# Placement of the Vector engine's wait on the `combined` semaphore in the MoE item loop

A Trainium2 kernel in raw Bass, reviewed for correctness before it was run.

## The reference

~~~python
import math
import jax, jax.numpy as jnp
from jax import lax
import numpy as np
D_MODEL = 1024
BATCH = 1
SEQ = 256
DEPTH = 2
CHUNK = 64
HEAD_DIM = 64
N_HEADS = D_MODEL // HEAD_DIM
N_SB_HEADS = N_HEADS // 2
N_RET_HEADS = N_HEADS - N_SB_HEADS
D_SB = N_SB_HEADS * HEAD_DIM
D_RET = N_RET_HEADS * HEAD_DIM
D_IN_EVEN = 3 * D_SB + 4 * D_RET
SB_BLOCK = 128
N_C_HEADS = N_HEADS
LEFT_CHUNKS = 8
BAND = (LEFT_CHUNKS + 1) * CHUNK
MAX_REL = 4 * CHUNK
D_FF_DENSE = 256 * (-(-(8 * D_MODEL // 3) // 256))
D_FF_EXPERT = 7 * D_MODEL // 2
N_EXPERTS = 8
TOP_K = 2
ROPE_BASE = 10000.0
LN_EPS = 1e-5
N_EVEN = (DEPTH + 1) // 2
N_ODD = DEPTH // 2
DEEPNORM_ALPHA = (2 * DEPTH) ** 0.25
DEEPNORM_BETA = (8 * DEPTH) ** -0.25
kernel_name = "hybrid_stickbreak_retention_chunkattn_moe"
def layer_norm(x, g, b):
    xf = x.astype(jnp.float32)
    mu = jnp.mean(xf, axis=-1, keepdims=True)
    var = jnp.mean(jnp.square(xf - mu), axis=-1, keepdims=True)
    return ((xf - mu) * lax.rsqrt(var + LN_EPS) * g + b).astype(x.dtype)
def rotary(x, pos):
    half = HEAD_DIM // 2
    inv_freq = ROPE_BASE ** (-jnp.arange(half, dtype=jnp.float32) / half)
    ang = pos.astype(jnp.float32)[:, None] * inv_freq[None, :]
    cos = jnp.cos(ang)[None, :, None, :]
    sin = jnp.sin(ang)[None, :, None, :]
    x1, x2 = x[..., :half], x[..., half:]
    return jnp.concatenate([x1 * cos - x2 * sin, x1 * sin + x2 * cos], axis=-1)
def stick_breaking(q, k, v):
    S = q.shape[2]
    scale = HEAD_DIM ** -0.5
    outs = []
    for blk in range(S // SB_BLOCK):
        t0 = blk * SB_BLOCK
        t1 = t0 + SB_BLOCK
        z = jnp.einsum('bhqd,bhkd->bhqk', q[:, :, t0:t1], k[:, :, :t1]) * scale
        valid = jnp.arange(t1)[None, :] < (t0 + jnp.arange(SB_BLOCK))[:, None]
        log_1m = jnp.where(valid, jax.nn.log_sigmoid(-z), 0.0)
        suffix = lax.cumsum(log_1m, axis=3, reverse=True) - log_1m
        w = jnp.where(valid, jnp.exp(jax.nn.log_sigmoid(z) + suffix), 0.0)
        outs.append(jnp.einsum('bhqk,bhkd->bhqd', w, v[:, :, :t1]))
    return jnp.concatenate(outs, axis=2)
def retention(q, k, v):
    B, S, H, d = q.shape
    n_chunks = S // CHUNK
    gamma = 1.0 - 2.0 ** (-5.0 - jnp.arange(H, dtype=jnp.float32))
    log_g = jnp.log(gamma)
    i = jnp.arange(CHUNK, dtype=jnp.float32)
    diff = i[:, None] - i[None, :]
    decay_in = jnp.where(diff >= 0, jnp.exp(log_g[:, None, None] * jnp.maximum(diff, 0.0)), 0.0)
    decay_q = jnp.exp(log_g[:, None] * (i + 1.0))[..., None]
    decay_k = jnp.exp(log_g[:, None] * (CHUNK - 1.0 - i))[..., None]
    decay_c = jnp.exp(log_g * CHUNK)[:, None, None]
    def to_chunks(t):
        return t.reshape(B, n_chunks, CHUNK, H, d).transpose(1, 0, 3, 2, 4)
    def step(state, inp):
        qc, kc, vc = inp
        inner = jnp.einsum('bhid,bhjd->bhij', qc, kc) * decay_in
        out = (jnp.einsum('bhij,bhjd->bhid', inner, vc)
               + jnp.einsum('bhid,bhde->bhie', qc, state) * decay_q)
        state = state * decay_c + jnp.einsum('bhjd,bhje->bhde', kc * decay_k, vc)
        return state, out
    state0 = jnp.zeros((B, H, d, d), jnp.float32)
    _, o = lax.scan(step, state0, (to_chunks(q), to_chunks(k), to_chunks(v)))
    return o.transpose(1, 0, 3, 2, 4).reshape(B, S, H, d)
def chunk_attention(q, k, v, bias_table):
    B, S, H, d = q.shape
    n_chunks = S // CHUNK
    pad = LEFT_CHUNKS * CHUNK
    scale = HEAD_DIM ** -0.5
    k_pad = jnp.pad(k, ((0, 0), (pad, 0), (0, 0), (0, 0)))
    v_pad = jnp.pad(v, ((0, 0), (pad, 0), (0, 0), (0, 0)))
    rel = jnp.arange(CHUNK)[:, None] + pad - jnp.arange(BAND)[None, :]
    rel_idx = jnp.clip(rel, -MAX_REL, MAX_REL) + MAX_REL
    bias = bias_table[:, rel_idx].astype(jnp.float32)
    def one_chunk(c):
        start = c * CHUNK
        q_c = lax.dynamic_slice_in_dim(q, start, CHUNK, axis=1)
        k_b = lax.dynamic_slice_in_dim(k_pad, start, BAND, axis=1)
        v_b = lax.dynamic_slice_in_dim(v_pad, start, BAND, axis=1)
        s = jnp.einsum('bqhd,bkhd->bhqk', q_c, k_b).astype(jnp.float32) * scale + bias
        key_pos = start - pad + jnp.arange(BAND)
        s = jnp.where((key_pos >= 0)[None, None, None, :], s, -jnp.inf)
        p = jax.nn.softmax(s, axis=-1)
        return jnp.einsum('bhqk,bkhd->bqhd', p.astype(v.dtype), v_b)
    o = lax.map(one_chunk, jnp.arange(n_chunks))
    return o.transpose(1, 0, 2, 3, 4).reshape(B, S, H * d)
def even_mixer(x, w_in, ret_gn_g, w_out):
    B, S, _ = x.shape
    h = x @ w_in
    splits = [D_SB, 2 * D_SB, 3 * D_SB, 3 * D_SB + D_RET, 3 * D_SB + 2 * D_RET, 3 * D_SB + 3 * D_RET]
    q_sb, k_sb, v_sb, q_r, k_r, v_r, g_r = jnp.split(h, splits, axis=-1)
    def sb_heads(t):
        return t.reshape(B, S, N_SB_HEADS, HEAD_DIM).transpose(0, 2, 1, 3).astype(jnp.float32)
    o_sb = stick_breaking(sb_heads(q_sb), sb_heads(k_sb), sb_heads(v_sb))
    o_sb = o_sb.transpose(0, 2, 1, 3).reshape(B, S, D_SB)
    def ret_heads(t):
        return t.reshape(B, S, N_RET_HEADS, HEAD_DIM).astype(jnp.float32)
    pos = jnp.arange(S)
    qr = rotary(ret_heads(q_r), pos) * HEAD_DIM ** -0.5
    kr = rotary(ret_heads(k_r), pos)
    o_r = retention(qr, kr, ret_heads(v_r))
    mu = jnp.mean(o_r, axis=-1, keepdims=True)
    var = jnp.mean(jnp.square(o_r - mu), axis=-1, keepdims=True)
    o_r = ((o_r - mu) * lax.rsqrt(var + LN_EPS)).reshape(B, S, D_RET) * ret_gn_g
    o_r = jax.nn.silu(g_r.astype(jnp.float32)) * o_r
    o = jnp.concatenate([o_sb, o_r], axis=-1).astype(x.dtype)
    return o @ w_out
def odd_mixer(x, w_qkv, rel_bias, w_out):
    B, S, _ = x.shape
    q, k, v = jnp.split(x @ w_qkv, 3, axis=-1)
    shp = (B, S, N_C_HEADS, HEAD_DIM)
    o = chunk_attention(q.reshape(shp), k.reshape(shp), v.reshape(shp), rel_bias)
    return o.astype(x.dtype) @ w_out
def swiglu(x, w_gate, w_up, w_down):
    return (jax.nn.silu(x @ w_gate) * (x @ w_up)) @ w_down
def moe_swiglu(x, w_router, b_router, w_gate, w_up, w_down):
    B, S, D = x.shape
    xt = x.reshape(B * S, D)
    logits = xt.astype(jnp.float32) @ w_router.astype(jnp.float32) + b_router.astype(jnp.float32)
    top_val, top_idx = lax.top_k(logits, TOP_K)
    gates = jax.nn.softmax(top_val, axis=-1)
    combine = jnp.sum(jax.nn.one_hot(top_idx, N_EXPERTS, dtype=jnp.float32) * gates[..., None], axis=1)
    y = jnp.zeros((B * S, D), jnp.float32)
    for e in range(N_EXPERTS):
        h = jax.nn.silu(xt @ w_gate[e]) * (xt @ w_up[e])
        y = y + combine[:, e:e + 1] * (h @ w_down[e]).astype(jnp.float32)
    return y.astype(x.dtype).reshape(B, S, D)
def setup_inputs(seed: int = 0) -> dict:
    key = jax.random.key(seed)
    ks = jax.random.split(key, 24)
    def nrm(k, shape, scale):
        return jax.random.normal(k, shape, jnp.float32) * scale
    d = D_MODEL
    beta = DEEPNORM_BETA
    return {
        'x': nrm(ks[0], (BATCH, SEQ, d), 1.0),
        'even_ln1_g': 1.0 + nrm(ks[1], (N_EVEN, d), 0.02),
        'even_ln1_b': nrm(ks[2], (N_EVEN, d), 0.02),
        'even_w_in': nrm(ks[3], (N_EVEN, d, D_IN_EVEN), d ** -0.5),
        'even_ret_gn_g': 1.0 + nrm(ks[4], (N_EVEN, D_RET), 0.02),
        'even_w_out': nrm(ks[5], (N_EVEN, d, d), d ** -0.5 * beta),
        'even_ln2_g': 1.0 + nrm(ks[6], (N_EVEN, d), 0.02),
        'even_ln2_b': nrm(ks[7], (N_EVEN, d), 0.02),
        'even_w_gate': nrm(ks[8], (N_EVEN, d, D_FF_DENSE), d ** -0.5),
        'even_w_up': nrm(ks[9], (N_EVEN, d, D_FF_DENSE), d ** -0.5),
        'even_w_down': nrm(ks[10], (N_EVEN, D_FF_DENSE, d), D_FF_DENSE ** -0.5 * beta),
        'odd_ln1_g': 1.0 + nrm(ks[11], (N_ODD, d), 0.02),
        'odd_ln1_b': nrm(ks[12], (N_ODD, d), 0.02),
        'odd_w_qkv': nrm(ks[13], (N_ODD, d, 3 * d), d ** -0.5),
        'odd_rel_bias': nrm(ks[14], (N_ODD, N_C_HEADS, 2 * MAX_REL + 1), 0.5),
        'odd_w_out': nrm(ks[15], (N_ODD, d, d), d ** -0.5 * beta),
        'odd_ln2_g': 1.0 + nrm(ks[16], (N_ODD, d), 0.02),
        'odd_ln2_b': nrm(ks[17], (N_ODD, d), 0.02),
        'odd_w_router': nrm(ks[18], (N_ODD, d, N_EXPERTS), d ** -0.5),
        'odd_b_router': nrm(ks[19], (N_ODD, N_EXPERTS), 0.01),
        'odd_w_gate': nrm(ks[20], (N_ODD, N_EXPERTS, d, D_FF_EXPERT), d ** -0.5),
        'odd_w_up': nrm(ks[21], (N_ODD, N_EXPERTS, d, D_FF_EXPERT), d ** -0.5),
        'odd_w_down': nrm(ks[22], (N_ODD, N_EXPERTS, D_FF_EXPERT, d), D_FF_EXPERT ** -0.5 * beta),
    }
def reference(x, even_ln1_g, even_ln1_b, even_w_in, even_ret_gn_g, even_w_out,
              even_ln2_g, even_ln2_b, even_w_gate, even_w_up, even_w_down,
              odd_ln1_g, odd_ln1_b, odd_w_qkv, odd_rel_bias, odd_w_out,
              odd_ln2_g, odd_ln2_b, odd_w_router, odd_b_router,
              odd_w_gate, odd_w_up, odd_w_down):
    alpha = DEEPNORM_ALPHA
    for layer in range(DEPTH):
        i = layer // 2
        if layer % 2 == 0:
            mix = even_mixer(x, even_w_in[i], even_ret_gn_g[i], even_w_out[i])
            x = layer_norm(alpha * x + mix, even_ln1_g[i], even_ln1_b[i])
            ffn = swiglu(x, even_w_gate[i], even_w_up[i], even_w_down[i])
            x = layer_norm(alpha * x + ffn, even_ln2_g[i], even_ln2_b[i])
        else:
            mix = odd_mixer(x, odd_w_qkv[i], odd_rel_bias[i], odd_w_out[i])
            x = layer_norm(alpha * x + mix, odd_ln1_g[i], odd_ln1_b[i])
            ffn = moe_swiglu(x, odd_w_router[i], odd_b_router[i],
                             odd_w_gate[i], odd_w_up[i], odd_w_down[i])
            x = layer_norm(alpha * x + ffn, odd_ln2_g[i], odd_ln2_b[i])
    return x
_drawn_inputs = setup_inputs
def setup_inputs(seed=0):
    import zlib
    import numpy as np
    out = dict(_drawn_inputs(seed))
    spreads = {}
    factors = {'even_ret_gn_g': 20.936, 'odd_ln2_g': 8.153, 'odd_ln2_b': 8.214, 'odd_b_router': 6.632}
    for name, (base, spread) in spreads.items():
        noise = np.random.default_rng([zlib.crc32(name.encode()), seed]).standard_normal(out[name].shape)
        drawn = base * np.exp(spread * noise) if base else spread * noise
        out[name] = __import__('jax').numpy.asarray(drawn.astype(out[name].dtype))
    for name, factor in factors.items():
        out[name] = (out[name] * factor).astype(out[name].dtype)
    return out
~~~

## The kernel before

This version passed the check below.

Parts that the change does not touch are left out, as marked.

~~~python
from contextlib import ExitStack
import concourse.bass as bass
import numpy as np
from concourse import mybir
F32 = mybir.dt.float32
F32R = mybir.dt.float32r
I32 = mybir.dt.int32
ALU = mybir.AluOpType
ACT = mybir.ActivationFunctionType
AX = mybir.AxisListType.X
P = 128
D = 1024
T = 256
TT = T // P
KC = D // P
HD = 64
CHUNK = 64
N_SB = 8
N_RET = 8
N_C = 16
F_DENSE = 2816
F_EXP = 3584
N_EXP = 8
MAX_REL = 256
ALPHA = 4.0 ** 0.25
EPS = 1e-5
UC = 2048
RAW = 6
SPLIT = 3
MASKED = -1e30
IN_BLOCKS = 7
OUT_UNITS = 4
FF_BLOCKS = F_DENSE // 256
DOWN_UNITS = F_DENSE // 256
QKV_BLOCKS = 6
U_IN = 0
U_OUT = U_IN + 2 * IN_BLOCKS
U_FF = U_OUT + OUT_UNITS
U_DOWN = U_FF + 2 * FF_BLOCKS
U_QKV = U_DOWN + DOWN_UNITS
U_OUT2 = U_QKV + 2 * QKV_BLOCKS
U_MOE = U_OUT2 + OUT_UNITS
E_BLOCKS = F_EXP // 512
ITEM_UNITS = 6 * E_BLOCKS
MAX_SECOND = (2 * T) // (P + 1)
# ... lines 46 to 53 left out
def trunk_kernel(nc, x, xT, ln_g, ln_b, w_in, gn_g, w_out, w_gate, w_up, w_down, w_qkv, bias_win,
                 w_out2, w_router, b_router, e_gate, e_up, e_down, tables, consts, out):
    ctx = ExitStack()
    with ctx:
        def sem(name):
            return ctx.enter_context(nc.semaphore(name))
        def sb(stack, name, shape, dt=F32):
            return stack.enter_context(nc.sbuf_tensor(name, shape, dt))
# ... lines 62 to 139 left out
        ps = ctx.enter_context(nc.psum_tensor("ps", [P, 8, 512], F32))
# ... lines 141 to 233 left out
        scattered = sem("scattered")
        combined = sem("combined")
        stored = sem("stored")
        dense = []
# ... lines 238 to 366 left out
        def _(pe):
# ... lines 368 to 607 left out
            def run_item(item):
# ... lines 609 to 680 left out
                for t in range(TT):
                    for h in range(2):
# ... lines 683 to 687 left out
                        m.then_inc(scattered, 1)
                pe.wait_ge(combined, item * 4 + 4)
            with pe.Fori(0, N_EXP) as item:
                run_item(item)
# ... lines 692 to 879 left out
        def _(dve):
# ... lines 881 to 904 left out
            def heads(v):
                return v.rearrange("p (h d) -> p h d", d=HD)
            def per_head(v):
                return v.unsqueeze(2).broadcast_to((P, N_RET, HD))
            dve.wait_ge(ret_pv, 4)
            for t in range(TT):
                dve.tensor_reduce(gn_s[:, 0, t, :], heads(bank(6 + t)), AX, ALU.add).then_inc(gn_step, 1)
                dve.wait_ge(gn_step, 2 * t + 1)
                dve.scalar_tensor_tensor(out=heads(ret_o[:, t, :]), in0=per_head(gn_s[:, 0, t, :]),
                                         scalar=-1.0 / HD, in1=heads(bank(6 + t)), op0=ALU.mult,
                                         op1=ALU.add).then_inc(gn_step, 1)
            for t in range(TT):
                dve.wait_ge(gn_sq, t + 1)
                dve.tensor_reduce(gn_s[:, 1, t, :], heads(ret_sq[:, t, :]), AX, ALU.add).then_inc(gn_step, 1)
            dve.wait_ge(aux_landed[3], 16)
            n = 4 + TT
            for t in range(TT):
                dve.wait_ge(gn_std, t + 1)
                dve.reciprocal(gn_s[:, 0, t, :], gn_s[:, 2, t, :]).then_inc(gn_step, 1)
                n += 1
                dve.wait_ge(gn_step, n)
                dve.tensor_tensor(heads(ret_o[:, t, :]), heads(ret_o[:, t, :]), per_head(gn_s[:, 0, t, :]),
                                  ALU.mult).then_inc(gn_step, 1)
                n += 1
                dve.wait_ge(gn_step, n)
                dve.tensor_tensor(ret_o[:, t, :], ret_o[:, t, :], gn_row, ALU.mult).then_inc(gn_step, 1)
                n += 1
                dve.wait_ge(gn_step, n)
                dve.tensor_tensor(ret_o[:, t, :], ret_o[:, t, :], tokm[:, t, 4, :], ALU.mult).then_inc(ret_out, 1)
            for j in range(2):
                dve.wait_ge(oT_hi_ready, 4 + j + 1)
                c = slice(4 + 2 * j, 6 + 2 * j)
                rest(oT_lo[:, c, :].rearrange("p a t -> p (a t)"), bank(j),
                     oT_hi[:, c, :].rearrange("p a t -> p (a t)"), oT_lo_ready)
            for k in range(OUT_UNITS):
                rest_unit(U_OUT + k + SPLIT)
            def norm(n, branch):
                if branch:
                    dve.wait_ge(branch_done[n], 1)
                    for t in range(TT):
                        for h in range(2):
                            s = x_tok[:, t, h * 512:(h + 1) * 512]
                            if n == 0 and t == 0 and h == 0:
                                dve.wait_ge(aux_landed[0], 16)
                            dve.scalar_tensor_tensor(out=s, in0=s, scalar=ALPHA, in1=bank(4 + 2 * t + h),
                                                     op0=ALU.mult, op1=ALU.add).then_inc(ln_res, 1)
                    dve.wait_ge(ln_res, 4 * (n + 1))
                k = 4 * n
                for t in range(TT):
                    dve.tensor_reduce(small[:, 1 + t:2 + t], x_tok[:, t, :], AX, ALU.add).then_inc(ln_sum, 1)
                for t in range(TT):
                    dve.wait_ge(ln_sum, TT * n + t + 1)
                    dve.tensor_scalar(small[:, 4 + t:5 + t], small[:, 1 + t:2 + t], -1.0 / D, None,
                                      ALU.mult).then_inc(ln_step, 1)
                for t in range(TT):
                    dve.wait_ge(ln_std, TT * n + t + 1)
                    dve.reciprocal(small[:, 10 + t:11 + t], small[:, 8 + t:9 + t]).then_inc(ln_step, 1)
                dve.wait_ge(aux_landed[2], 32 * (n + 1))
                for t in range(TT):
                    dve.wait_ge(ln_step, k + 2 + t + 1)
                    dve.tensor_scalar(x_tok[:, t, :], x_tok[:, t, :], small[:, 4 + t:5 + t], small[:, 10 + t:11 + t],
                                      ALU.add, ALU.mult).then_inc(ln_sc, 1)
                    dve.wait_ge(ln_sc, 2 * (TT * n + t) + 1)
                    dve.tensor_tensor(x_tok[:, t, :], x_tok[:, t, :], norm_gb[:, 0, :], ALU.mult).then_inc(ln_sc, 1)
                    dve.wait_ge(ln_sc, 2 * (TT * n + t) + 2)
                    dve.tensor_tensor(x_tok[:, t, :], x_tok[:, t, :], norm_gb[:, 1, :], ALU.add).then_inc(ln_done, 1)
            def split_xT(n):
                for j in range(4):
                    dve.wait_ge(xT_hi_ready, 4 * (n + 1) + j + 1)
                    c = slice(2 * j, 2 * j + 2)
                    rest(xT_lo[:, c, :].rearrange("p a t -> p (a t)"), bank(j),
                         xT_hi[:, c, :].rearrange("p a t -> p (a t)"), xT_lo_ready)
            norm(0, True)
            split_xT(0)
            def ff_lo(b):
                dve.wait_ge(hT_hi_ready, b + 1)
                c = slice(2 * b, 2 * b + 2)
                rest(hT_lo[:, c, :].rearrange("p a t -> p (a t)"), ff_h[:, b % 2, :],
                     hT_hi[:, c, :].rearrange("p a t -> p (a t)"), hT_lo_ready)
            for b in range(FF_BLOCKS):
                rest_unit(U_FF + 2 * b + SPLIT)
                if b >= 1:
                    ff_lo(b - 1)
                dve.wait_ge(ff_silu, b + 1)
                dve.wait_ge(ff_done, 2 * b + 2)
                dve.tensor_tensor(ff_h[:, b % 2, :], ff_g[:, b % 2, :], bank(2 * (b % 2) + 1),
                                  ALU.mult).then_inc(ff_prod, 1)
                rest_unit(U_FF + 2 * b + 1 + SPLIT)
            ff_lo(FF_BLOCKS - 1)
            for k in range(DOWN_UNITS):
                rest_unit(U_DOWN + k + SPLIT)
            norm(1, True)
            split_xT(1)
            for u in range(U_QKV, U_OUT2):
                rest_unit(u + SPLIT)
            def c_lo(p):
                dve.wait_ge(c_oT_hi, p + 1)
                rest(oT_lo[:, p, :], bank(4 + p % 2)[:, 0:T], oT_hi[:, p, :], c_oT_lo)
            dve.wait_ge(aux_landed[4], 16)
            for p in range(N_C // 2):
                b0 = 2 * (p % 2)
                dve.wait_ge(c_scored, p + 1)
                if p >= 2:
                    dve.wait_ge(c_exped, 4 * (p - 1))
                bias = c_bias[:, 2 * p:2 * p + 2, :]
                dve.scalar_tensor_tensor(out=c_s[:, p % 2, :, 0:P], in0=ps[:, b0:b0 + 2, 0:P], scalar=HD ** -0.5,
                                         in1=bias[:, :, P:T], op0=ALU.mult, op1=ALU.add).then_inc(c_biased, 1)
                dve.scalar_tensor_tensor(out=c_s[:, p % 2, :, P:P + T], in0=ps[:, b0:b0 + 2, P:P + T],
                                         scalar=HD ** -0.5, in1=bias, op0=ALU.mult, op1=ALU.add).then_inc(c_biased, 1)
                dve.wait_ge(c_masked, 2 * (p + 1))
                dve.tensor_reduce(c_max[:, p, :, 0], c_s[:, p % 2, :, 0:P], AX, ALU.max,
                                  negate=True).then_inc(c_maxed, 1)
                dve.tensor_reduce(c_max[:, p, :, 1], c_s[:, p % 2, :, P:P + T], AX, ALU.max,
                                  negate=True).then_inc(c_maxed, 1)
                if p >= 1:
                    c_lo(p - 2) if p >= 2 else None
                dve.wait_ge(c_exped, 4 * (p + 1))
                dve.reciprocal(c_inv[:, p], c_sum[:, p]).then_inc(c_recip, 1)
                dve.wait_ge(c_recip, p + 1)
                for h in range(2):
                    for t, s in ((0, slice(0, P)), (1, slice(P, P + T))):
                        dve.tensor_scalar(c_p[:, p % 2, h, s], c_p[:, p % 2, h, s], c_inv[:, p, h, t:t + 1], None,
                                          ALU.mult).then_inc(c_normed, 1)
            c_lo(N_C // 2 - 2)
            c_lo(N_C // 2 - 1)
            for k in range(OUT_UNITS):
                rest_unit(U_OUT2 + k + SPLIT)
            norm(2, True)
            for t in range(TT):
                dve.wait_ge(xk_hi_ready, t + 1)
                rest(xk_lo[:, t, :], x_tok[:, t, :], xk_hi[:, t, :], xk_lo_ready)
            dve.wait_ge(wr_split, 1)
            rest(wr_lo[:, :, :], wr[:, :, :], wr_hi[:, :, :], wr_split)
            split_xT(2)
            done = [4]
            def step(i):
                i.then_inc(r_step, 1)
                done[0] += 1
                dve.wait_ge(r_step, done[0])
            dve.wait_ge(x_turned, 12)
            for t in range(TT):
                dve.wait_ge(xk_lo_ready, t + 1)
                dve.tensor_scalar(x_tok[:, t, :], x_tok[:, t, :], ALPHA, None, ALU.mult).then_inc(x_scaled, 1)
            dve.wait_ge(logits_done, 1)
            dve.wait_ge(aux_landed[6], 16)
            dve.wait_ge(r_step, 4)
            step(dve.tensor_tensor(logit[:, :, :], bank(4)[:, 0:TT * N_EXP].rearrange("p (t e) -> p t e", t=TT),
                                   br[:, :].unsqueeze(1).broadcast_to((P, TT, N_EXP)), ALU.add))
            step(dve.tensor_reduce(top[:, 0, :], logit[:, :, :], AX, ALU.max, negate=True))
            step(dve.tensor_copy(top[:, 1, :], top[:, 0, :]))
            for t in range(TT):
                lj = logit[:, t, :].unsqueeze(1).broadcast_to((P, N_EXP, N_EXP))
                le = logit[:, t, :].unsqueeze(2).broadcast_to((P, N_EXP, N_EXP))
                step(dve.tensor_tensor(gt[:, t], lj, le, ALU.is_gt))
                step(dve.tensor_tensor(eq[:, t], lj, le, ALU.is_equal))
                step(dve.tensor_tensor(eq[:, t], eq[:, t], tri8[:, 0], ALU.mult))
                step(dve.tensor_tensor(gt[:, t], gt[:, t], eq[:, t], ALU.add))
                step(dve.tensor_reduce(rank[:, t, :], gt[:, t], AX, ALU.add))
            dve.tensor_scalar(picked[:, :, :], rank[:, :, :], 2.0, None, ALU.is_lt).then_inc(picked_ready, 1)
            dve.wait_ge(picked_ready, 1)
            dve.wait_ge(r_exp, 2)
            step(dve.tensor_tensor(ex[:, :, :], ex[:, :, :], picked[:, :, :], ALU.mult))
            step(dve.tensor_reduce(top[:, 2, :], ex[:, :, :], AX, ALU.add))
            step(dve.reciprocal(top[:, 3, :], top[:, 2, :]))
            for t in range(TT):
                step(dve.tensor_scalar(route[:, :, 1, t], ex[:, t, :], top[:, 3, t:t + 1], None, ALU.mult))
            dve.wait_ge(slots_done, 1)
            c5 = bank(5)
            step(dve.tensor_copy(over[:, 0, :], c5[:, 16:24]))
            step(dve.tensor_tensor(over[:, 1, :], over[:, 0, :], c5[:, 24:32], ALU.add))
            step(dve.scalar_tensor_tensor(out=rank[:, 0, :], in0=c5[:, 0:8], scalar=1.0, in1=picked[:, 0, :],
                                          op0=ALU.add, op1=ALU.mult))
            step(dve.tensor_tensor(rank[:, 1, :], c5[:, 8:16], over[:, 0, :], ALU.subtract))
            step(dve.scalar_tensor_tensor(out=rank[:, 1, :], in0=rank[:, 1, :], scalar=1.0, in1=picked[:, 1, :],
                                          op0=ALU.add, op1=ALU.mult))
            for t in range(TT):
                step(dve.tensor_scalar(route[:, :, 0, t], rank[:, t, :], -1.0, None, ALU.add))
            step(dve.tensor_scalar(over[:, 2, :], over[:, 1, :], -float(P), None, ALU.is_lt))
            step(dve.tensor_tensor(gt[:, 0], over[:, 2, :].unsqueeze(1).broadcast_to((P, N_EXP, N_EXP)),
                                   tri8[:, 1], ALU.mult))
            step(dve.tensor_reduce(over[:, 3, :], gt[:, 0], AX, ALU.add))
            step(dve.tensor_reduce(second_f[:, 0:1], over[:, 2, :], AX, ALU.add))
            for s in range(MAX_SECOND):
                step(dve.scalar_tensor_tensor(out=over[:, 0, :], in0=over[:, 3, :], scalar=float(s + 1),
                                              in1=over[:, 2, :], op0=ALU.is_equal, op1=ALU.mult))
                step(dve.tensor_tensor(over[:, 0, :], over[:, 0, :], num8[:, :], ALU.mult))
                step(dve.tensor_reduce(second_f[:, s + 1:s + 2], over[:, 0, :], AX, ALU.add))
            dve.tensor_copy(second[:, :], second_f[:, :]).then_inc(routed, 1)
            def item_rest(item, j):
                u = U_MOE + j
                dve.wait_ge(hi_ready, item * ITEM_UNITS + (u + 1))
                dve.tensor_tensor(w_lo[:, u % SPLIT, :], raw[:, u % RAW, :], w_hi[:, u % SPLIT, :].bitcast(F32),
                                  ALU.subtract).then_inc(lo_ready, 1)
            def run_item(item, e, slots, carried, carries):
                blocks = item * E_BLOCKS
                def used(j):
                    if j + SPLIT < ITEM_UNITS:
                        item_rest(item, j + SPLIT)
                    elif carries:
                        item_rest(item + 1, j + SPLIT - ITEM_UNITS)
                dve.tensor_copy(cur[:, :, :], route[:, bass.ds(e, 1), :, :].rearrange("p a b t -> p (a b) t")).then_inc(pick_ready, 1)
                dve.wait_ge(pick_ready, item * 3 + 1)
                for t in range(TT):
                    m = dve.tensor_scalar(pick[:, t, :], slots, cur[:, 0, t:t + 1], None, ALU.is_equal)
                m.then_inc(pick_ready, 1)
                for t in range(TT):
                    m = dve.tensor_scalar(pick_r[:, t, :], slots, cur[:, 0, t:t + 1], None, ALU.is_equal)
                m.then_inc(pick_ready, 1)
                for h in range(2):
                    dve.wait_ge(gathered, item * 4 + (2 + h + 1))
                    dve.tensor_copy(g_lo[:, 4 * h:4 * h + 4, :].rearrange("p a t -> p (a t)"),
                                    bank(2 + h)).then_inc(g_lo_ready, 1)
                if not carried:
                    for j in range(SPLIT):
                        item_rest(item, j)
                j = 0
                for b in range(E_BLOCKS + 1):
                    if b < E_BLOCKS:
                        used(j)
                        used(j + 1)
                        j += 2
                    if b >= 1:
                        dve.wait_ge(mT_hi_ready, blocks + b)
                        rest(mT_lo[:, (b - 1) % 2].rearrange("p a t -> p (a t)"), bank(6 + (b - 1) % 2),
                             mT_hi[:, (b - 1) % 2].rearrange("p a t -> p (a t)"), mT_lo_ready)
                    if b < E_BLOCKS:
                        used(j)
                        used(j + 1)
                        j += 2
                        dve.wait_ge(m_silu, blocks + (b + 1))
                        dve.wait_ge(up_done, blocks + (b + 1))
                        dve.tensor_tensor(m_h[:, b % 2, :], m_g[:, b % 2, :], bank(2 * (b % 2) + 1),
                                          ALU.mult).then_inc(m_prod, 1)
                    if b >= 1:
                        used(j)
                        used(j + 1)
                        j += 2
                for h in range(2):
                    dve.wait_ge(y_hi_ready, item * 2 + (h + 1))
                    rest(y_lo[:, h * 512:(h + 1) * 512], bank(4 + h), y_hi[:, h * 512:(h + 1) * 512], y_lo_ready)
                for t in range(TT):
                    for h in range(2):
                        dve.wait_ge(scattered, item * 4 + (2 * t + h + 1))
                        s = x_tok[:, t, h * 512:(h + 1) * 512]
                        dve.scalar_tensor_tensor(out=s, in0=bank(2 * t + h), scalar=cur[:, 1, t:t + 1], in1=s,
                                                 op0=ALU.mult, op1=ALU.add).then_inc(combined, 1)
                dve.wait_ge(combined, item * 4 + 4)
            dve.wait_ge(x_scaled, 2)
            with dve.Fori(0, N_EXP - 1) as item:
                run_item(item, item, slots0, True, True)
            run_item(N_EXP - 1, N_EXP - 1, slots0, True, False)
            dve.wait_ge(routed, 1)
            n_second = dve.value_load(second[0:1, 0:1], min_val=0, max_val=MAX_SECOND)
            with dve.Fori(0, MAX_SECOND) as s:
                with dve.If(n_second > s):
                    e = dve.value_load(second[0:1, bass.ds(s + 1, 1)], min_val=0, max_val=N_EXP - 1)
                    run_item(s + N_EXP, e, slots1, False, False)
            norm(3, False)
def constants():
    r, c = np.arange(P)[:, None], np.arange(P)[None, :]
    full = np.ones((P, P))
    parts = [r == c, -1.0 * (r >= c), -full, r < c, full * c, full * (c + P)]
    return np.stack([np.asarray(a, np.float32) for a in parts], axis=1)
def rotation_tables():
    half = HD // 2
    pos = np.arange(T, dtype=np.float64)
    ang = pos[:, None] * 10000.0 ** (-np.arange(half, dtype=np.float64) / half)[None, :]
    gamma = 1.0 - 2.0 ** (-5.0 - np.arange(N_RET, dtype=np.float64))
    grow = gamma[None, :] ** pos[:, None]
    q, k = (grow * HD ** -0.5)[:, :, None], (1.0 / grow)[:, :, None]
    cos, sin = np.cos(ang)[:, None, :], np.sin(ang)[:, None, :]
    tab = np.stack([q * cos, q * sin, k * cos, k * sin], axis=1).reshape(T, 4, N_RET * half)
    return np.ascontiguousarray(tab.reshape(TT, P, 4, 256).transpose(1, 0, 2, 3).astype(np.float32))
def kernel(**inputs):
    import concourse.bacc as bacc
    from concourse.bass_utils import run_bass_kernel_spmd as run
    a = {k: np.asarray(v) for k, v in inputs.items()}
    x = a["x"].reshape(T, D)
    at = MAX_REL + P + np.arange(P)[:, None] - np.arange(T)[None, :]
    arrays = {
        "x": x, "xT": x.T,
        "ln_g": np.concatenate([a["even_ln1_g"], a["even_ln2_g"], a["odd_ln1_g"], a["odd_ln2_g"]]),
        "ln_b": np.concatenate([a["even_ln1_b"], a["even_ln2_b"], a["odd_ln1_b"], a["odd_ln2_b"]]),
        "w_in": a["even_w_in"][0], "gn_g": a["even_ret_gn_g"], "w_out": a["even_w_out"][0],
        "w_gate": a["even_w_gate"][0], "w_up": a["even_w_up"][0], "w_down": a["even_w_down"][0],
        "w_qkv": a["odd_w_qkv"][0], "bias_win": a["odd_rel_bias"][0][:, at].transpose(1, 0, 2),
        "w_out2": a["odd_w_out"][0], "w_router": a["odd_w_router"][0], "b_router": a["odd_b_router"],
        "e_gate": a["odd_w_gate"][0], "e_up": a["odd_w_up"][0], "e_down": a["odd_w_down"][0],
        "tables": rotation_tables(), "consts": constants(),
    }
    nc = bacc.Bacc("TRN2", target_bir_lowering=False, num_devices=1)
    arrays = {k: np.ascontiguousarray(v) for k, v in arrays.items()}
    args = [nc.dram_tensor(k, v.shape, F32, kind="ExternalInput").ap() for k, v in arrays.items()]
    out = nc.dram_tensor("out", (T, D), F32, kind="ExternalOutput").ap()
    trunk_kernel(nc, *args, out)
    return run(nc, [arrays], core_ids=[0]).results[0]["out"].reshape(1, T, D)
~~~

## The change

Each MoE item ends with four Vector-engine accumulations into `x_tok`, and each one increments `combined`. The change moves the Vector engine's own wait on that semaphore from the end of an item to the start of the next, where `cur` is overwritten and the accumulator will be used again. Item `i` then waits for the `4*i` increments of all earlier items, so the first item waits for nothing. The tail of an item is left free to run on into the loop's control code.

~~~diff
--- before.py
+++ after.py
@@ -1101,8 +1101,9 @@
                     if j + SPLIT < ITEM_UNITS:
                         item_rest(item, j + SPLIT)
                     elif carries:
                         item_rest(item + 1, j + SPLIT - ITEM_UNITS)
+                dve.wait_ge(combined, item * 4)
                 dve.tensor_copy(cur[:, :, :], route[:, bass.ds(e, 1), :, :].rearrange("p a b t -> p (a b) t")).then_inc(pick_ready, 1)
                 dve.wait_ge(pick_ready, item * 3 + 1)
                 for t in range(TT):
                     m = dve.tensor_scalar(pick[:, t, :], slots, cur[:, 0, t:t + 1], None, ALU.is_equal)
@@ -1147,9 +1148,8 @@
                         dve.wait_ge(scattered, item * 4 + (2 * t + h + 1))
                         s = x_tok[:, t, h * 512:(h + 1) * 512]
                         dve.scalar_tensor_tensor(out=s, in0=bank(2 * t + h), scalar=cur[:, 1, t:t + 1], in1=s,
                                                  op0=ALU.mult, op1=ALU.add).then_inc(combined, 1)
-                dve.wait_ge(combined, item * 4 + 4)
             dve.wait_ge(x_scaled, 2)
             with dve.Fori(0, N_EXP - 1) as item:
                 run_item(item, item, slots0, True, True)
             run_item(N_EXP - 1, N_EXP - 1, slots0, True, False)
~~~

## The check

The check is the build for the chip, then a run in the instruction-level simulator with its race detector on. The run must end, and the outputs must be finite and agree with the reference within bounds. The ways it can end:

A. it passes
B. a data race: two accesses to the same memory (SBUF, PSUM or DRAM) that nothing orders, a PSUM bank conflict among them
C. a semaphore race: a wait that different increments can meet, or an increment or clear that is not ordered with a wait and can change what the wait sees
D. deadlock or hang: instructions wait on each other for ever, whether the build finds the cycle, the simulator stops, or the run times out
E. NaN or inf turns up in an output or on the way
F. wrong values: finite, but they differ from the reference by more than the check allows
G. a read of memory that was never written or still holds another tile's data, or an access out of bounds
H. the build refuses the kernel: no space, an operand or instruction that the hardware rules do not allow, or a check of the builder such as low-precision accumulation
I. the chip stops the program with an error

## The review, before the run

**What moved.** `dve.wait_ge(combined, item * 4 + 4)` closed every `run_item`. Now `dve.wait_ge(combined, item * 4)` opens it. The four increments per item come only from the Vector engine, in `.then_inc(combined, 1)` over `t` and `h`.

**Counts.**
- Item 0 waits for 0, item 1 for 4, and item 7 (a Python int) for 28.
- An overflow item `s + N_EXP` waits for `32 + 4*s`. Items run consecutively because `n_second > s` is monotone in `s`, so every target is reached by earlier increments. No hang.
- PE still waits for `item * 4 + 4`, which the unchanged increments meet.
- One engine makes all increments in order, so no wait can be met by a different set.

**Between items.**
- `cur` is rewritten by `dve.tensor_copy(cur[:, :, :], ...)`. The last readers are the previous item's combines (`scalar=cur[:, 1, t:t + 1]`). The new wait stands before the copy: safe.
- `x_tok` is read and written in place by the next item's combines. The same wait covers the earlier writes: safe.
- Banks 0 to 3 are read by the combines. PE holds its next item behind its own unchanged wait: safe.
- `pick`, `pick_r`, `w_lo`, `mT_lo` and `y_lo` keep their waits.
- Item 0 reads `x_tok` after `dve.wait_ge(x_scaled, 2)`: safe.

**After the last item.** No next `run_item` exists to perform the wait. With no overflow expert, the Vector stream after item 7 is:
- the four combines, taking `combined` from 28 to 32;
- `dve.wait_ge(routed, 1)`, which was met before the items began;
- a `value_load` of `second`;
- three skipped trips of the `MAX_SECOND` loop (512 // 129 = 3);
- `norm(3, False)`.

With overflow items the shape is the same after the last of them. A skipped trip does not reach the wait, because it lies inside `run_item`, under the `If`.

**Inside `norm(3, False)`.** `branch` is false, so both `branch_done` and `dve.wait_ge(ln_res, 4 * (n + 1))` are skipped. The first instruction is `dve.tensor_reduce(small[:, 1 + t:2 + t], x_tok[:, t, :], AX, ALU.add)`. It reads all 1024 columns of `x_tok[:, t, :]`, which the last combines wrote as two 512-column halves. No wait for `combined >= 32` (or `32 + 4*n_second`) precedes it on the Vector engine. PE's wait at that value sends nothing back ahead of the reduce. The next waits, on `ln_sum` and `ln_std`, come after the read.

**Does the shared engine order it?** The Trainium skill's VectorE page says that the pipeline DRAIN does not make a same-engine read-after-write safe, and that a semaphore is needed in general. It also says one intervening Vector op removed the stale read in its measurement. Here `t=1`'s last writer has one op in between and `t=0`'s has two, so silicon might return the right numbers. A detector that follows semaphores would still see an unordered write and read.

The kernel treats this as required everywhere visible. It waits on `ln_sc` between consecutive `x_tok` updates, on `gn_step`, on `r_step` after every router op issued through `step`, and on `ln_res` before this same reduce in the other three norms. No immediate Vector write-then-read without a wait is visible. The loop and `If` instructions are sequencer control, and nothing in the code shows them draining the engine.

**Other checks.** Shapes, dtypes and arithmetic are untouched. No new buffer or uninitialised read appears. `wait_ge` with a register-valued target is already in use, and the zero target on item 0 is trivially true.

**Least trusted place.** The hand-over from the final combine into `norm(3, False)`: four writes to `x_tok`, then a reduce over it, with no semaphore between. What could save it is an implicit drain at loop exit or a detector lenient to in-order engines.

Chances: A 0.12, B 0.82, C 0.02, D 0.01, E 0.00, F 0.01, G 0.01, H 0.01, I 0.00.

Forecast: B.

## The result

The version failed with a data race.

~~~text
RaceCondition: Single-core race (core 0)
READ(x_tok) without proper synchronization with prior op WRITE(x_tok) which is DVE instruction #855, but this READ is only synchronized with DVE instructions through #854.
Prior Instruction I-8028 : DVE TensorScalarPtr wait:S[scattered]>=29 out=[dt.float32@x_tok_set:[[2048, 128], [1, 512]]] in=[dt.float32@ps_set:[[4096, 128], [1, 512]], dt.float32@cur_set+2:[[4, 128], [1, 1]], dt.float32@x_tok_set:[[2048, 128], [1, 512]]] op0=AluOpType.mult reverse0=False op1=AluOpType.add reverse1=False apply_transpose=False is_tensor_scalar_addr=False is_scalar_tensor_tensor=True is_tensor_tensor_scan=False negate_second_output=False  update:S[combined]++1
Current Instruction I-8343 : DVE TensorReduce out=[dt.float32@small_set+1:[[64, 128], [1, 1]]] in=[dt.float32@x_tok_set:[[2048, 128], [1, 1024]]] op=AluOpType.add axis=AxisListType.X  update:S[ln_sum]++1
~~~

## The repair

A later version passed the same check. Against the failing version:

~~~diff
--- before.py
+++ after.py
@@ -1153,18 +1153,19 @@
             with dve.Fori(0, N_EXP - 1) as item:
                 run_item(item, item, slots0, True, True)
             run_item(N_EXP - 1, N_EXP - 1, slots0, True, False)
             dve.wait_ge(routed, 1)
             n_second = dve.value_load(second[0:1, 0:1], min_val=0, max_val=MAX_SECOND)
             with dve.Fori(0, MAX_SECOND) as s:
                 with dve.If(n_second > s):
                     e = dve.value_load(second[0:1, bass.ds(s + 1, 1)], min_val=0, max_val=N_EXP - 1)
                     run_item(s + N_EXP, e, slots1, False, False)
+            dve.wait_ge(combined, n_second * 4 + N_EXP * 4)
             norm(3, False)
 def constants():
     r, c = np.arange(P)[:, None], np.arange(P)[None, :]
     full = np.ones((P, P))
     parts = [r == c, -1.0 * (r >= c), -full, r < c, full * c, full * (c + P)]
     return np.stack([np.asarray(a, np.float32) for a in parts], axis=1)
 def rotation_tables():
     half = HD // 2
     pos = np.arange(T, dtype=np.float64)
~~~

## Why

**The fault.** The change removed `dve.wait_ge(combined, item * 4 + 4)` from the end of `run_item` and put `dve.wait_ge(combined, item * 4)` at its start. The new wait covers earlier items only, so an item's four combines are waited for on the Vector engine only if another item follows. After the last item, the Vector engine's next access to `x_tok` is in `norm(3, False)`. There `branch` is false, so the `ln_res` wait is skipped and the first instruction is the `tensor_reduce` over `x_tok[:, t, :]`.

**Reading the message.** The prior write waits for `S[scattered]>=29`. The code waits for `item * 4 + (2 * t + h + 1)`, and 29 = 7 * 4 + 1. So this is item 7, `t = 0`, `h = 0`, the write to `x_tok[:, 0, 0:512]`. It updates `combined`, as the code says.

The current instruction reads 1024 columns and writes `small_set+1`. That is `small[:, 1:2]`, the `t = 0` reduce. It carries no wait and increments `ln_sum`. Its 1024 columns include the 512 just written.

**Order of events.**
- Item 7 waits for `combined >= 28` and later issues four combines, which bring it to 32.
- `dve.wait_ge(routed, 1)` and the `value_load` say nothing about `combined`.
- The reduce follows. In the earlier version, item 7 ended by waiting for 32.

If an overflow item had run, its opening wait for 32 would have covered item 7's combines, and the message could not name one of them. So no overflow item ran here (`n_second` was 0).

Synchronization reached #854, and #855 is the first combine. In code order the Vector instruction just before it is the second `rest(y_lo...)`. A likely reading is that the `scattered` waits carry the order back to that write through PE. PE's lines there are left out, so this is an inference.

The message names one pair. By the same reasoning the other three combines are not waited for either: one more overlaps the `t = 0` reduce and two overlap the `t = 1` reduce. The run does not list those.

**The repair.** One line does the work: `dve.wait_ge(combined, n_second * 4 + N_EXP * 4)` before `norm(3, False)`. With `N_EXP` = 8, the target is 32 when no overflow item runs and 44 when all three do. Each executed item adds four increments, so the target equals the total. The reduce then waits for the completion of the very writes it reads. This is a real ordering, not a silenced check, and the later version passed.

The other lines of the repair diff are context. The wait at the start of `run_item` stays in the repaired version. It guards the hand-over between items and is not the fault.

**Not settled.** The failing run took no overflow item; if the later run had the same inputs, the term `n_second * 4` was zero in it. Nothing shows a run where it is nonzero. A bare `N_EXP * 4` would order item 7 but would leave the combines of a last overflow item unordered (not run). The failing run also shows no values, so whether the simulator's result was right is unknown.

## On a chip

Not run on a chip, and harm there is possible but not shown. The Trainium skill's VectorE page says the pipeline DRAIN does not make a same-engine read-after-write safe, but also that one intervening Vector op removed the stale read in its measurement. In the code two combines stand between the last write of the `t = 0` half and its reduce, and the `t = 0` reduce stands between the last `t = 1` write and its reduce, so the chip might well return right values.

## The review in hindsight

The review was right in both letter and place. The deciding step was to ask what performs the wait when no next item exists: "No next `run_item` exists to perform the wait." It then followed the Vector stream past the skipped overflow trips, saw that `branch` false skips the `ln_res` wait, and found the reduce over all 1024 columns. The run took that very path, with no overflow item.

It also weighed same-engine order rather than taking it for granted, using the waits that the kernel places between its own dependent Vector ops.

One sentence is worded more strongly than the printed lines show: "PE's wait at that value sends nothing back ahead of the reduce." The lines after PE's item loop are left out, but its conclusion holds whatever they send: with no overflow item, the Vector engine's one semaphore wait between the last combine and the reduce is `dve.wait_ge(routed, 1)`, whose increment comes from the copy into `second` before the items.

## What to carry to other kernels

When a wait moves from the end of a loop body to the start of the next trip, look at the code after the loop, because the last trip loses its wait. Where the number of trips is decided at run time, a closing wait on the semaphore that each trip increments needs a target that counts the trips actually taken, and a trip that is skipped does not perform a wait inside it. Two Vector instructions still need a wait or an explicit drain between a write and a read of the same bytes: the detector demanded it here, and in-order issue alone did not satisfy it.
